# A change to a kernel

A Trainium2 kernel in Tile. Each change is traced through the code before it is run; then its result is given, and at the end why.

## The inputs

From the reference program:

~~~python
D_MODEL = 1024
BATCH = 1
SEQ = 1024
DEPTH = 1
N_HEADS = 8
N_KV_GROUPS = 2
GROUP_SIZE = N_HEADS // N_KV_GROUPS
HEAD_DIM = 64
NSA_WIDTH = N_HEADS * HEAD_DIM
KV_WIDTH = N_KV_GROUPS * HEAD_DIM
CMP_STRIDE = 16
CMP_BLOCK = 2 * CMP_STRIDE
CMP_HIDDEN = 256
SEL_BLOCK = 64
SEL_PER_CMP = SEL_BLOCK // CMP_STRIDE
N_SELECT = 16
WINDOW = 512
Q_BLOCK = 128
LRU_WIDTH = 512
LRU_BLOCKS = 8
LRU_BLOCK_DIM = LRU_WIDTH // LRU_BLOCKS
CONV_WIDTH = 4
LRU_C = 8.0
N_BUCKETS = 32
MAX_DISTANCE = 128
N_BRANCHES = 2
EPS = 1e-6
NEG = -1e30
FORCE_SCORE = 1e9
IN_SIZES = (NSA_WIDTH, 6 * KV_WIDTH, NSA_WIDTH, 3 * N_HEADS, LRU_WIDTH, LRU_WIDTH, N_BRANCHES * D_MODEL)
D_IN = NSA_WIDTH + 6 * KV_WIDTH + NSA_WIDTH + 3 * N_HEADS + LRU_WIDTH + LRU_WIDTH + N_BRANCHES * D_MODEL
kernel_name = "hybrid_nsa_rglru_gated_block"
_drawn_inputs = setup_inputs
def setup_inputs(seed: int = 0) -> dict:
    key = jax.random.key(seed)
    ks = jax.random.split(key, 24)
    nrm = lambda k, shape, s: jax.random.normal(k, shape, jnp.float32) * s
    u = jax.random.uniform(ks[17], (LRU_WIDTH,), jnp.float32, 0.9, 0.999)
    sig = u ** (1.0 / LRU_C)
    lru_lambda = jnp.log(sig) - jnp.log1p(-sig)
    return {
        "x": nrm(ks[0], (BATCH, SEQ, D_MODEL), 1.0),
        "norm_gain": 1.0 + nrm(ks[1], (D_MODEL,), 0.1),
        "w_in": nrm(ks[2], (D_MODEL, D_IN), D_MODEL ** -0.5),
        "q_norm_gain": 1.0 + nrm(ks[3], (HEAD_DIM,), 0.1),
        "k_norm_gain": 1.0 + nrm(ks[4], (3, HEAD_DIM), 0.1),
        "cmp_pe": nrm(ks[5], (2, CMP_BLOCK, HEAD_DIM), 0.5),
        "cmp_w1": nrm(ks[6], (2, CMP_BLOCK * HEAD_DIM, CMP_HIDDEN), (CMP_BLOCK * HEAD_DIM) ** -0.5),
        "cmp_b1": nrm(ks[7], (2, CMP_HIDDEN), 0.02),
        "cmp_w2": nrm(ks[8], (2, CMP_HIDDEN, HEAD_DIM), CMP_HIDDEN ** -0.5),
        "rel_bias": nrm(ks[9], (N_BUCKETS, N_HEADS), 0.5),
        "conv_w": nrm(ks[10], (CONV_WIDTH, LRU_WIDTH), CONV_WIDTH ** -0.5),
        "conv_b": nrm(ks[11], (LRU_WIDTH,), 0.02),
        "lru_wa": nrm(ks[12], (LRU_BLOCKS, LRU_BLOCK_DIM, LRU_BLOCK_DIM), LRU_BLOCK_DIM ** -0.5),
        "lru_ba": nrm(ks[13], (LRU_WIDTH,), 0.02),
        "lru_wx": nrm(ks[14], (LRU_BLOCKS, LRU_BLOCK_DIM, LRU_BLOCK_DIM), LRU_BLOCK_DIM ** -0.5),
        "lru_bx": nrm(ks[15], (LRU_WIDTH,), 0.02),
        "lru_lambda": lru_lambda,
        "w_proj_a": nrm(ks[18], (NSA_WIDTH, D_MODEL), NSA_WIDTH ** -0.5),
        "w_proj_b": nrm(ks[19], (LRU_WIDTH, D_MODEL), LRU_WIDTH ** -0.5),
        "w_out": nrm(ks[20], (D_MODEL, D_MODEL), D_MODEL ** -0.5),
    }
def setup_inputs(seed=0):
    import zlib
    import numpy as np
    out = dict(_drawn_inputs(seed))
    spreads = {}
    factors = {'q_norm_gain': 8.0,
     'k_norm_gain': 8.0,
     'cmp_b1': 8.0,
     'rel_bias': 3.438,
     'lru_ba': 64.0,
     'lru_bx': 43.839}
    for name, (base, spread) in spreads.items():
        noise = np.random.default_rng([zlib.crc32(name.encode()), seed]).standard_normal(out[name].shape)
        drawn = base * np.exp(spread * noise) if base else spread * noise
        out[name] = __import__('jax').numpy.asarray(drawn.astype(out[name].dtype))
    for name, factor in factors.items():
        out[name] = (out[name] * factor).astype(out[name].dtype)
    return out
~~~

## The kernel

This version passes the check below. Parts that the changes do not touch are left out, as marked.

~~~python
import itertools
from contextlib import ExitStack, contextmanager
import numpy as np
import concourse.bass as bass
import concourse.tile as tile
from concourse import mybir
from concourse.masks import make_identity
FT = mybir.dt.float32
FR = mybir.dt.float32r
AF = mybir.ActivationFunctionType
OP = mybir.AluOpType
AX = mybir.AxisListType
PSUM = bass.MemoryType.PSUM
DRAM = bass.MemoryType.DRAM
S = 1024
DM = 1024
NT = S // 128
NH = 8
HD = 64
EPS = 1e-6
NEG = -1e30
NF = 383
NB = 71
SMALL = (("gain", 8), ("kgain", 192), ("qgain", 64), ("w4", 128), ("lru_p", 32), ("cb1", 4), ("pe", 32))
NSMALL = sum(w for _, w in SMALL)
NROW = NF + 16 * NB
WTOK = 1048
NTILE = 9
NEV = 3
EARLY = 12
PB = (4, 2, 1, 2)
QB = ((0, 1, 0, 1, 0), (0, 1, 0, 1, 0))
FB = (0.5, 0.0, 0.5, 0.0, 0.3, 0, 0.7, 0.3, 0, 1.2, 0, 0.4, 0.0, 0.0, 0.2, 0, 0.4, 0, 0, 0.3, 0.3, 0.2, 0.8, 0, 0.4, 0, 0.2, 1.0, 1.5, 2.3, 0.3, 1.1)
BE = 1
SO = (1, 1)
FK = (0.76, 0.9, 0.55, 0.83, 0.85, 0.72, 0.76, 0.57, 0.97, 0.83, 1.48, 0.92, 1.82, 0.98, 4.13, 0.51, 1.1, 1.05, 0.77, 1.39, 1.4, 0.25, 0.33, 1.21, 1.1, 0.31, 2.28, 0.52, 1.99, 0.43, 2.43, 2.51)
F_Q = 9.66
QE = 0x77
RW = 1
LE = 1
IE = 0
ORD = "0c1c0c2c1c323"
YE = 0
JE = 15
UE = 15
C0 = 0
CE = 0
OFF = {(2, 1): 2560, (1, 1): 1536, (1, 0): 2560, (0, 1): 3584}
NPL = 3
XW = 5
PF = 1
NE = 15
FW = 256
LOWP = 0
KEEPP = 1
UPE = 0
DQ = 1
DO = 0
NSQ = 2
NEO = 1
NEP = 1
F_MIN = 1.0
LAT = 14.0
LOOK = 13
F_PREP = 1.24
F_JOB = 1.16
F_LEAD = 3.13
def f(ap):
    return ap.bitcast(FT)
def fr(ap):
    return ap.bitcast(FR)
def build(tc, A, out, dbg=None):
    with ExitStack() as ctx:
        _build(ctx, tc, A, out, dbg)
def _build(ctx, tc, A, out, dbg):
    nc = tc.nc
    dbg = dbg or {}
    V, C, G, T = nc.vector, nc.scalar, nc.gpsimd, nc.tensor
    EN = (G, V)
    dma = nc.sync.dma_start
    def dst(o, i):
        (dma, nc.gpsimd.dma_start, nc.scalar.dma_start)[DQ if tail else 0](o, i)
    def pool(name, bufs=1, space=None):
        st = ctx.enter_context(ExitStack())
        kw = {"space": space} if space else {}
        return st, st.enter_context(tc.tile_pool(name=name, bufs=bufs, **kw))
    _, K = pool("const")
    _, ST = pool("stream")
    _, PS = pool("psum", 1, PSUM)
    _, DR = pool("dram", 1, DRAM)
    @contextmanager
    def urgent(by):
        tc.cur_priority -= by
        yield
        tc.cur_priority += by
    def ps(name, bufs):
        return PS.tile([128, 512], FT, name=name, bufs=bufs)
    def ps_s():
        return ps("ps_s", PB[0])
    def ps_t():
        return ps("ps_t", PB[1])
    def ps_o():
        return ps("ps_o", PB[2])
    def ps_f(most):
        if tail:
            return next(tail[0])()[:, 0:most]
        return (ps("ps_f", PF) if PF else ps_s())[:, 0:min(most, FW)]
    def ps_5():
        return next(early)()
    def rotation():
        n = PB[0] + PF
        return itertools.cycle([(lambda: ps("ps_f", PF)) if k * PF // n != (k + 1) * PF // n else ps_s for k in range(n)])
    early = rotation()
    def ta(dt=FT):
        return K.tile([128, S], dt, name="t", bufs=NTILE)
    tail = []
    def te():
        if tail:
            return next(tail[1])
        return K.tile([128, 512], FT, name="ev", bufs=NEV)
    def te2(tag):
        return K.tile([128, 512], FT, name=tag, bufs={"eo": NEO, "ep": NEP}[tag])
    def t_st():
        return K.tile([128, 512], FT, name="st", bufs=4)
    def t_l(h, k):
        return K.tile([128, 4096], FR, name=("big_l0", "big_l1")[h]).rearrange("p (k n) -> p k n", k=k)
    def p_slc():
        return K.tile([128, 4 * WTOK], FT, name="p_slc", bufs=1)
    def p_win():
        return K.tile([128, 2560], FT, name="p_win", bufs=1)
    def mm3(o, lh, ll, rh, rl, first, last):
        T.matmul(o, lh, rh, start=first, stop=False)
        T.matmul(o, lh, rl, start=False, stop=False)
        T.matmul(o, ll, rh, start=False, stop=last)
    def wload(raw_ap):
        raw = ST.tile([128, WTOK], FT, name="w_raw", bufs=2)[:, :raw_ap.shape[-1]]
        dma(raw, raw_ap)
        return raw
    def wsplit(raw, k, into=None, E=None):
        if into is None:
            into = [ST.tile([128, WTOK], FR, name=n, bufs=2)[:, :raw.shape[-1]] for n in ("w_hi", "w_lo")]
        hi, lo = into
        C.activation(hi, raw, AF.Copy)
        (E or (V if tail else G)).tensor_tensor(out=lo, in0=raw, in1=f(hi), op=OP.subtract)
        return [x.rearrange("p (k n) -> p k n", k=k) for x in (hi, lo)]
    def wtile(raw_ap, k, into=None, E=None):
        return wsplit(wload(raw_ap), k, into, E)
    def rsq(o, ss, eps, p, w):
        G.tensor_scalar(out=o, in0=ss, scalar1=1.0, scalar2=eps, op0=OP.mult, op1=OP.add)
        G.tensor_tensor(out=o, in0=o, in1=nhalf[0:p, 0:w], op=OP.pow)
    ident_r = K.tile([128, 128], FR, name="ident_r")
# ... lines 152 to 156 left out
    small = K.tile([128, NSMALL], FT, name="small")
    part = {}
    c0 = 0
    for n_, w in SMALL:
# ... lines 161 to 163 left out
    hT_h = K.tile([128, 8, S], FR, name="big_h")
    hT_l = [t_l(h, 8) for h in range(2)]
    nhalf = K.tile([128, 8], FT, name="nhalf")
    V.memset(nhalf, -0.5)
    ssq = K.tile([128, 8], FT, name="ssq")
    rstd = K.tile([128, 8], FT, name="rstd")
    xt = [ta() for _ in range(NT)]
    for tb in range(4):
# ... lines 172 to 174 left out
    for tb in range(4, 8):
# ... lines 176 to 178 left out
    for half in range(2):
# ... lines 180 to 186 left out
        for kc in range(8):
# ... lines 188 to 194 left out
    kcT = K.tile([128, 2, 2, 64], FR, name="kcT")
    vcc = K.tile([128, 2, 2, 64], FR, name="vcc")
    V.tensor_scalar(out=part["kgain"], in0=part["kgain"], scalar1=HD ** 0.5, scalar2=None, op0=OP.mult)
# ... lines 198 to 200 left out
    cbias = K.tile([128, NH, 64], FT, name="cbias")
    bg = K.tile([128, 2, NT, 12], FT, name="bg")
    def chunk_half(o, wh, wl, half):
        t = slice(half * 512, (half + 1) * 512)
        for kc in range(8):
            mm3(o, wh[:, kc], wl[:, kc], hT_h[:, kc, t], hT_l[half][:, kc], kc == 0, kc == 7)
    def chunk(c):
        E = EN[(CE >> c) & 1]
        wh, wl = wsplit(first.pop(0), 8, None, E) if first else wtile(A["w_in"][c], 8, None, E)
        s = []
        for half in range(2):
            s.append(ps_5())
            chunk_half(s[half], wh, wl, half)
        return s
    rows_t = DR.tile([NH, NROW], FT, name="rows")
    rows = rows_t[:, :]
    rel = K.tile([32, NH], FT, name="rel")
    dma(rel, A["rel"])
    for c0 in range(0, NROW, 512):
# ... lines 220 to 226 left out
        V.tensor_tensor(out=neg, in0=o[0:NH, :w], in1=neg, op=OP.add)
# ... lines 228 to 232 left out
    gw = K.tile([128, 2, S], FR, name="bias")
# ... lines 234 to 239 left out
    V.tensor_tensor(out=gw_l, in0=gw_raw, in1=f(gw_h), op=OP.subtract)
    cb1 = part["cb1"].rearrange("p (j h) -> p j h", j=2)
    pe = part["pe"].rearrange("p (j l) -> p j l", j=2)
    y = K.tile([128, 8, 4], FT, name="spt")
    V.tensor_scalar(out=y[:, 0], in0=lam, scalar1=-1.0, scalar2=None, op0=OP.mult)
    V.tensor_tensor(out=y[:, 1], in0=lam, in1=y[:, 0], op=OP.min)
    C.activation(y[:, 2], y[:, 1], AF.Exp)
    V.tensor_scalar(out=y[:, 3], in0=y[:, 2], scalar1=2.0, scalar2=None, op0=OP.add)
    V.reciprocal(y[:, 3], y[:, 3])
    V.tensor_tensor(out=y[:, 3], in0=y[:, 3], in1=y[:, 2], op=OP.mult)
    V.tensor_tensor(out=y[:, 4], in0=y[:, 3], in1=y[:, 3], op=OP.mult)
    V.memset(y[:, 5], 1.0 / 19)
    for n in (17, 15, 13, 11, 9, 7, 5, 3, 1):
        V.tensor_tensor(out=y[:, 5], in0=y[:, 5], in1=y[:, 4], op=OP.mult)
        V.tensor_scalar(out=y[:, 5], in0=y[:, 5], scalar1=1.0 / n, scalar2=None, op0=OP.add)
    V.tensor_tensor(out=y[:, 5], in0=y[:, 5], in1=y[:, 3], op=OP.mult)
    V.tensor_scalar(out=y[:, 6], in0=y[:, 0], scalar1=0.0, scalar2=0.5, op0=OP.max, op1=OP.mult)
    V.tensor_tensor(out=y[:, 5], in0=y[:, 5], in1=y[:, 6], op=OP.add)
    m4sp = K.tile([128, 4], FT, name="m4sp")
    V.tensor_scalar(out=m4sp, in0=y[:, 5], scalar1=-8.0, scalar2=None, op0=OP.mult)
    yb = DR.tile([4, 128, S], FT, name="yb")
    def lru(n):
        s = chunk(2 * n)
        u = ta()
        for half in range(2):
# ... lines 265 to 278 left out
        si = K.tile([128, 2, 64 + S], FT, name="kTs", bufs=1)
        sg, i = si[:, 0, :S], si[:, 1, :S]
        for half in range(2):
# ... lines 282 to 294 left out
        C.activation(a, r, AF.Tanh, scale=sc)
        C.activation(q, a, AF.Sqrt, scale=-1.0)
# ... lines 297 to 301 left out
        V.scalar_tensor_tensor(out=a, in0=a, scalar=1.0, in1=r, op0=OP.add, op1=OP.mult)
        V.scalar_tensor_tensor(out=q, in0=q, scalar=2.0, in1=r, op0=OP.mult, op1=OP.mult)
        EN[IE].tensor_tensor(out=i, in0=i, in1=uc, op=OP.mult)
        EN[JE >> n & 1].tensor_tensor(out=i, in0=i, in1=q, op=OP.mult)
        V.tensor_tensor_scan(out=q, data0=a, data1=i, initial=0.0, op0=OP.mult, op1=OP.add)
# ... lines 307 to 309 left out
    def compress():
# ... lines 311 to 317 left out
        for j in range(2):
# ... lines 319 to 331 left out
            for q in range(8):
                t = te() if q % 2 else K.tile([128, 512], FT, name=("ph", "pl")[q // 2 % 2], bufs=(2, NPL)[q // 2 % 2])
# ... lines 334 to 383 left out
    bias = K.tile([128, NH, 256], FT, name="bias")
    for q in range(2):
        raw = ta().rearrange("p (h j) -> p h j", h=4)
        dma(raw, bass.AP(tensor=rows.tensor, offset=rows.offset + 4 * q * NROW, ap=[[1, 128], [NROW, 4], [1, 256]]))
        V.tensor_copy(bias[:, q * 4:(q + 1) * 4], raw[:, :, ::-1])
    raw = ta()[:, 0:512].rearrange("p (h j) -> p h j", h=8)
# ... lines 390 to 394 left out
    kTs = K.tile([128, 2, 64 + S], FR, name="kTs", bufs=1)
    kT = [[kTs[:, hl, 64:] for hl in range(2)], [ta(FR) for _ in range(2)]]
    vv = [ta(FR).rearrange("p (t a d) -> p t a d", t=8, a=2) for _ in range(2)]
    qkv1 = DR.tile([NT, 128, 512], FT, name="qkv1")
    def qkv(g):
        big = fr(p_slc())
        raw = [wload(A["w_tok"][g, k]) for k in range(2)]
        if RW >> g & 1:
            win = p_win()
            for k in range(2):
                raw.append(win[:, k * WTOK:(k + 1) * WTOK])
                dma(raw[2 + k], A["w_tok"][g, 2 + k])
        ws = []
        for k in range(4):
            into = [big[:, c * WTOK:(c + 1) * WTOK] for c in (2 * k - 4, 2 * k - 3)] if k > 1 else None
            if k == len(raw):
                raw.append(wload(A["w_tok"][g, k]))
            ws.append(wsplit(raw[k], 2, into, EN[(QE >> (4 * g + k)) & 1]))
        for tb in range(NT - 1, -1, -1):
            o = [ps_5(), ps_5()]
            t = slice(tb * 128, (tb + 1) * 128)
            tl = slice(tb % 4 * 128, (tb % 4 + 1) * 128)
            for kc in range(8):
                wh, wl = ws[kc // 2]
                for j in range(2):
                    c = slice(j * 262, (j + 1) * 262)
                    mm3(o[j][:, 0:262], hT_h[:, kc, t], hT_l[tb // 4][:, kc, tl], wh[:, kc % 2, c], wl[:, kc % 2, c],
                        kc == 0, kc == 7)
                if kc < 7:
                    yield 0.655
            e = te()
            with urgent(UPE if g else 0):
                C.activation(e[:, 0:262], o[0][:, 0:262], AF.Copy)
                C.activation(e[:, 262:512], o[1][:, 0:250], AF.Copy)
                (V.tensor_copy if BE else C.copy)(bg[:, g, tb], o[1][:, 250:262])
            if g:
                dma(qkv1[tb], e)
            else:
                preps.append(prep(0, tb, e))
                todo.add(tb)
            yield 0.655
        C.activation(bg[:, g], bg[:, g], AF.Tanh, scale=0.5)
        V.tensor_scalar(out=bg[:, g], in0=bg[:, g], scalar1=0.5, scalar2=0.5, op0=OP.mult, op1=OP.add)
    preps = []
    todo = set()
    def prep_stage():
        if preps:
            try:
                next(preps[0])
            except StopIteration:
                preps.pop(0)
    def prep(g, tb, e=None):
        if e is None:
            e = te2("ep")
            dma(e, qkv1[tb])
            yield
        tk = slice(tb * 128, (tb + 1) * 128)
        ev = e[:, 0:384].rearrange("p (n d) -> p n d", n=6)
        sq = K.tile([128, 6, 64], FT, name="sq", bufs=NSQ)
        C.activation(sq, ev, AF.Square)
        ss = K.tile([128, 6], FT, name="ss", bufs=2)
        V.tensor_reduce(out=ss, in_=sq, op=OP.add, axis=AX.X)
        rsq(ss, ss, HD * EPS, 128, 6)
        yield
        V.tensor_tensor(out=sq, in0=ev, in1=ss[:, :, None].to_broadcast([128, 6, 64]), op=OP.mult)
        G.tensor_tensor(out=sq[:, 0:4], in0=sq[:, 0:4], in1=gq[:, None, :].to_broadcast([128, 4, 64]), op=OP.mult)
        G.tensor_tensor(out=sq[:, 4:6], in0=sq[:, 4:6], in1=kgain[:, 1:3], op=OP.mult)
        yield
        st = K.tile([128, 4, 2, 64], FR, name="st", bufs=4)
        C.activation(st[:, :, 0], sq[:, 0:4], AF.Copy)
        V.tensor_tensor(out=st[:, :, 1], in0=sq[:, 0:4], in1=f(st[:, :, 0]), op=OP.subtract)
        s2 = K.tile([128, 2, 2, 2, 64], FR, name="st", bufs=4)
        y2 = sq[:, 4:6, None, :].to_broadcast([128, 2, 2, 64])
        C.activation(s2[:, :, 0], y2, AF.Copy)
        V.tensor_tensor(out=s2[:, :, 1], in0=y2, in1=f(s2[:, :, 0]), op=OP.subtract)
        ev = e[:, 384:512].rearrange("p (b d) -> p b d", b=2)
        for b in range(2):
            C.activation(vv[b][:, tb, 0], ev[:, b], AF.Copy)
            G.tensor_tensor(out=vv[b][:, tb, 1], in0=ev[:, b], in1=f(vv[b][:, tb, 0]), op=OP.subtract)
        yield
        pt = ps_t()
        for h in range(4):
            T.transpose(fr(pt[:, h * 128:(h + 1) * 128]), st[:, h].rearrange("p a d -> p (a d)"), ident_r)
        for h in range(4):
            (V.tensor_copy if h % 2 else C.copy)(qT[h][:, tk], pt[:, h * 128:(h + 1) * 128])
        yield
        pt = ps_t()
        for b in range(2):
            for hl in range(2):
                T.transpose(fr(pt[:, (b * 2 + hl) * 128:(b * 2 + hl + 1) * 128]),
                            s2[:, b, hl].rearrange("p a d -> p (a d)"), ident_r)
        for b in range(2):
            for hl in range(2):
                (V.tensor_copy if hl else C.copy)(kT[b][hl][:, tk],
                                                  pt[:, (b * 2 + hl) * 128:(b * 2 + hl + 1) * 128])
        todo.discard(tb)
        yield
    ga = DR.tile([8, 128, S], FT, name="ga")
    gb = DR.tile([8, 128, S], FT, name="gb")
    gn = DR.tile([4, 128, S], FT, name="gn")
    yo = DR.tile([NH, 64, S], FT, name="yo")
    mb = DR.tile([8, 128, S], FT, name="mb")
    room = {}
    def scores(g, i, br, st):
# ... lines 499 to 501 left out
        lead = 0 if br else 64
        if br and i > 2:
            p, off = p_win(), 0
        else:
            if br == 0 and i > 3:
                room[g] = p_slc()
            p, off = room[g], OFF.get((i, br), 0)
        p = p[:, off:off + 4 * n].rearrange("p (h k) -> p h k", h=4)
        w = lead + n
        cuts = [0, w] if w <= 512 else [0, min(512, w - 256), w] if w <= 1024 else [0, lead, lead + n // 2, w]
        if not br:
            pc = K.tile([128, 4, 64], FT, name="pc", bufs=1)
            mc = K.tile([128, 4, 4], FT, name="mxc", bufs=2)
# ... lines 515 to 517 left out
            if i == NT - 1:
                C.activation(kTs[:, :, 0:64], f(kcT[:, g]), AF.Copy)
        def job(h):
            hh = g * 4 + h
            mx = K.tile([128, 12], FT, name="mx", bufs=6)
            m = 0
            part = []
            for c0, c1 in zip(cuts, cuts[1:]):
                s = ps_s()[:, 0:c1 - c0]
                for hl in range(2):
                    rhs = kT[1][hl][:, b0 * 128 + c0:b0 * 128 + c1] if br else kTs[:, hl, c0:c1]
                    T.matmul(s, qT[h][:, i * 128:(i + 1) * 128], rhs, start=(hl == 0), stop=(hl == 1))
                cc = 0
                if c0 < lead:
                    cs = s[:, 0:nc_]
                    V.tensor_tensor_reduce(out=cs, in0=cs, in1=cbias[:, hh, 64 - nc_:], scale=1.0, scalar=-3e38,
                                           op0=OP.add, op1=OP.max, accum_out=mc[:, 0, h:h + 1])
                    V.tensor_scalar(out=mc[:, 0, h:h + 1], in0=mc[:, 0, h:h + 1], scalar1=-1.0, scalar2=1e29,
                                    op0=OP.mult, op1=OP.min)
                    C.activation(pc[:, h, 0:nc_], cs, AF.Exp, bias=mc[:, 0, h:h + 1], accum_out=mc[:, 1, h:h + 1])
                    cc = lead
                k0, k1 = c0 + cc - lead, c1 - lead
                if k0 == k1:
                    continue
                part.append((s[:, cc:], k0, k1))
                if br == 1 and i >= 4 and k0 == 0:
                    sv = s[:, 0:128]
                    V.tensor_tensor_reduce(out=sv, in0=sv, in1=w4, scale=1.0, scalar=-3e38, op0=OP.add, op1=OP.max,
                                           accum_out=mx[:, m:m + 1])
                    m += 1
# ... lines 548 to 554 left out
                if k0 < k1:
                    sv = s[:, cc:]
                    V.tensor_tensor_reduce(out=sv, in0=sv, in1=bias[:, hh, 256 - (n - k0):256 - (n - k1)], scale=1.0,
                                           scalar=-3e38, op0=OP.add, op1=OP.max, accum_out=mx[:, m:m + 1])
                    m += 1
            V.tensor_reduce(out=mx[:, 6:7], in_=mx[:, 0:m], op=OP.max, axis=AX.X, negate=True)
            for j, (sv, k0, k1) in enumerate(part):
                C.activation(p[:, h, k0:k1], sv, AF.Exp, bias=mx[:, 6:7], accum_out=mx[:, 7 + j:8 + j])
            if len(part) > 1:
                V.tensor_tensor(out=mx[:, 7:8], in0=mx[:, 7:8], in1=mx[:, 8:9], op=OP.add)
            V.reciprocal(mx[:, 9:10], mx[:, 7:8])
            G.tensor_scalar(out=p[:, h], in0=p[:, h], scalar1=mx[:, 9:10],
                            scalar2=bg[:, g, i, 4 * (br + 1) + h:4 * (br + 1) + h + 1], op0=OP.mult, op1=OP.mult)
            if h == 3 and not br:
                V.tensor_scalar(out=mc[:, 1], in0=mc[:, 1], scalar1=1e-30, scalar2=None, op0=OP.max)
                V.reciprocal(mc[:, 2], mc[:, 1])
# ... lines 571 to 574 left out
    def tr(p, c0):
        pt = ps_t()
        for h in range(4):
            ins = T.transpose(pt[:, h * 128:(h + 1) * 128], p[h][:, c0:c0 + 128], ident)
        marks.append(ins.ins)
        ph = K.tile([128, 512], FR, name="ph", bufs=2)
        pl = K.tile([128, 512], FR, name="pl", bufs=NPL)
        C.activation(ph, pt, AF.Copy)
        V.tensor_tensor(out=pl, in0=pt, in1=f(ph), op=OP.subtract)
        return ph, pl
    def tr_c(pc):
        pt = ps_t()
        for q in range(2):
            ins = T.transpose(pt[:, q * 128:(q + 1) * 128], pc[:, 2 * q:2 * q + 2].rearrange("p h c -> p (h c)"), ident)
        marks.append(ins.ins)
        ph = K.tile([128, 512], FR, name="ph", bufs=2)
        pv_ = ph.rearrange("p (q h t) -> p q h t", q=2, h=2)
        for h in range(2):
            src = pt[64 * h:64 * h + 64, 0:256].rearrange("p (q t) -> p q t", q=2)
            C.activation(pv_[0:64, :, h], src, AF.Copy)
            V.tensor_tensor(out=pv_[64:128, :, h], in0=src, in1=f(pv_[0:64, :, h]), op=OP.subtract)
        return ph
    def pv(o, pp, v, first):
        vf = v.rearrange("p a d -> p (a d)")
        T.matmul(o, vf, pp[0], start=first, stop=False)
        T.matmul(o, vf, pp[1], start=False, stop=False)
    def pv_c(o, ph, v):
        T.matmul(o, v.rearrange("p a d -> p (a d)"), ph, start=False, stop=True)
    def finish(g, i, o):
        e = te2("eo")[0:64]
        C.activation(e, o[0:64], AF.Copy)
        V.tensor_tensor(out=e, in0=o[64:128], in1=e, op=OP.add)
        dma(yo[4 * g:4 * g + 4, :, i * 128:(i + 1) * 128].rearrange("h d t -> d h t"),
            e.rearrange("d (h t) -> d h t", h=4))
        finished.add((g, i))
        if g == 0:
            preps.append(prep(1, i))
            todo.add(i)
    def units(g):
        for i in range(NT - 1, -1, -1):
            st = {}
            def acc(i=i, st=st):
                if "o" not in st:
                    st["o"] = ps_o()
                return st["o"]
            def step(p, kb, b0, br, acc=acc):
                pp = tr(p, (kb - b0) * 128)
                return lambda: pv(acc(), pp, vv[br][:, kb], br == 1 and kb == b0)
            def last(i=i, st=st, acc=acc):
                ph = tr_c(st["pc"])
                def go():
                    pv_c(acc(), ph, vcc[:, g])
                    finish(g, i, st["o"])
                return go
            for br in (1, 0):
                b0 = max(0, i - 4) if br else 0
                def jobs(i=i, br=br, st=st):
                    st[br], js = scores(g, i, br, st)
                    return js
                steps = [lambda kb=kb, b0=b0, br=br, st=st, step=step: step(st[br], kb, b0, br)
                         for kb in range(b0, i + 1)]
                if not br:
                    steps.append(last)
                yield jobs, steps
    mT = {}
    def gated(half, y1):
        tk = slice(half * 512, (half + 1) * 512)
        ya = []
        for kc in range(4):
            yt, gt = te(), t_st()
            dma(yt, yo[2 * kc:2 * kc + 2, :, tk].rearrange("h d t -> (h d) t"))
            dma(gt, gn[kc, :, tk])
            V.scalar_tensor_tensor(out=yt, in0=yt, scalar=0.5, in1=gt, op0=OP.mult, op1=OP.mult)
            C.activation(gt, gt, AF.Tanh, scale=0.5)
            V.scalar_tensor_tensor(out=yt, in0=gt, scalar=1.0, in1=yt, op0=OP.add, op1=OP.mult)
            y2 = y1[:, kc] if y1 is not None else ta(FR)
            C.activation(y2[:, 0:512], yt, AF.Copy)
            V.tensor_tensor(out=y2[:, 512:], in0=yt, in1=f(y2[:, 0:512]), op=OP.subtract)
            ya.append(y2)
        return ya
    def merge(half, pa, m1, ya):
        tk = slice(half * 512, (half + 1) * 512)
        for m in range(8):
            gt, bt = te(), t_st()
            dma(gt, ga[m, :, tk])
            dma(bt, mb[m, :, tk])
            wh, wl = pa[m // 2]
            c = slice((m % 2) * 128, (m % 2 + 1) * 128)
            q = 0
            while q < 512:
                s = ps_f(512 - q)
                w = s.shape[-1]
                for kc in range(4):
                    mm3(s, wh[:, kc, c], wl[:, kc, c], ya[kc][:, q:q + w], ya[kc][:, 512 + q:512 + q + w],
                        kc == 0, kc == 3)
                    if kc < 3:
                        yield w * 0.00126
                tq = slice(q, q + w)
                with urgent(UPE):
                    V.scalar_tensor_tensor(out=gt[:, tq], in0=gt[:, tq], scalar=1.0, in1=s, op0=OP.add, op1=OP.mult)
                q += w
                if q < 512:
                    yield w * 0.00126
            (V if tail else G).tensor_tensor(out=gt, in0=gt, in1=bt, op=OP.add)
            mt = m1[:, m] if m1 is not None else ta(FR)
            C.activation(mt[:, 0:512], gt, AF.Copy, scale=0.5)
            V.scalar_tensor_tensor(out=mt[:, 512:], in0=gt, scalar=0.5, in1=f(mt[:, 0:512]),
                                   op0=OP.mult, op1=OP.subtract)
            mT[half, m] = mt
            yield w * 0.00126
    def side_work():
        seq = [("b", m) for m in range(8)] + [("n", m) for m in range(4)] + [("a", m) for m in range(8)]
        src = [(A["w_in"][{"b": 10, "n": 18, "a": 22}[k] + m], 8) for k, m in seq]
        src += [(A["w_pb"][t], 4) for t in range(4)]
        raw = [wload(src[k][0]) for k in range(2)]
        ws = {}
        def more():
            c = len(ws)
            if c < len(src):
                ws[c] = wsplit(raw.pop(0), src[c][1])
            if c + 2 < len(src):
                raw.append(wload(src[c + 2][0]))
        more()
        more()
        order = [(c, h) for c in range(18) for h in range(2)] + [(c, h) for h in range(2) for c in (18, 19)]
        for c, half in order:
            kind, m = seq[c]
            wh, wl = ws[c]
            e = te()
            q = 0
            while q < 512:
                o = ps_f(512 - q)
                w = o.shape[-1]
                t = slice(half * 512 + q, half * 512 + q + w)
                tl, eq = slice(q, q + w), e[:, q:q + w]
                for kc in range(8):
                    mm3(o, wh[:, kc], wl[:, kc], hT_h[:, kc, t], hT_l[half][:, kc, tl], kc == 0, kc == 7)
                    if kc < 7:
                        yield w * 0.00126
                with urgent(UPE):
                    if kind != "n":
                        C.activation(eq, o, AF.Tanh, scale=0.5)
                    elif (NE >> m) & 1:
                        V.tensor_copy(eq, o)
                    else:
                        C.activation(eq, o, AF.Copy)
                q += w
                yield w * 0.00126
            t = slice(half * 512, (half + 1) * 512)
            dma({"a": ga, "b": gb, "n": gn}[kind][m, :, t], e)
            if half:
                more()
            if (c, half) == (18, 0):
                yt = [t_st() for _ in range(4)]
                for kc in range(4):
                    dma(yt[kc], yb[kc, :, 0:512])
                y2 = ta().rearrange("p (k n) -> p k n", k=2)
                for kc in range(2):
                    dma(y2[:, kc], yb[kc, :, 512:])
        yb2 = []
        for half in range(2):
            yb2.append(t_l(half, 8))
            if half:
                yt = [y2[:, 0], y2[:, 1], t_st(), t_st()]
                for kc in range(2, 4):
                    dma(yt[kc], yb[kc, :, 512:])
            for kc in range(4):
                C.activation(yb2[half][:, kc], yt[kc], AF.Copy)
                V.tensor_tensor(out=yb2[half][:, 4 + kc], in0=yt[kc], in1=f(yb2[half][:, kc]), op=OP.subtract)
        for t4 in range(4):
            wh, wl = ws[20 + t4]
            for half in range(2):
                tk = slice(half * 512, (half + 1) * 512)
                for m in (2 * t4, 2 * t4 + 1):
                    c = slice((m % 2) * 128, (m % 2 + 1) * 128)
                    g_ = te()
                    dma(g_, gb[m, :, tk])
                    q = 0
                    while q < 512:
                        s = ps_f(512 - q)
                        w = s.shape[-1]
                        tq = slice(q, q + w)
                        for kc in range(4):
                            mm3(s, wh[:, kc, c], wl[:, kc, c], yb2[half][:, kc, tq], yb2[half][:, 4 + kc, tq],
                                kc == 0, kc == 3)
                            if kc < 3:
                                yield w * 0.00126
                        with urgent(UPE):
                            V.scalar_tensor_tensor(out=g_[:, tq], in0=g_[:, tq], scalar=1.0, in1=s,
                                                   op0=OP.add, op1=OP.mult)
                        q += w
                        yield w * 0.00126
                    dst(mb[m, :, tk], g_)
            more()
        d2 = [t_l(0, 4), t_l(1, 4)]
        for t in range(4):
            into = None if t < 2 else [d2[1][:, 2 * t - 4], d2[1][:, 2 * t - 3]]
            pa.append(wtile(A["w_pa"][t], 4, into))
        while (1, 4) not in finished:
            yield 0.0
        yield from merge(1, pa, K.tile([128, 8, S], FR, name="big_h"), gated_y.get(1) or gated(1, d2[0]))
    for _ in qkv(0):
        prep_stage()
    qkv1_ = qkv(1)
    next(qkv1_)
    pa = []
    gated_y = {}
    finished = set()
    marks = []
    side = itertools.chain(qkv1_, side_work())
    owed = [0.0]
    def fill(us):
        owed[0] += us
        while owed[0] > 0:
            p0 = tc.cur_priority
            tc.cur_priority = p0 + LOWP
            if LOOK and len(marks) >= LOOK:
                with tc.issue_after(marks[-LOOK]):
                    d = next(side, None)
            else:
                d = next(side, None)
            tc.cur_priority = p0 + (tc.cur_priority - p0 - LOWP if KEEPP else 0)
            if not d:
# ... lines 798 to 800 left out
    def attention():
        late = []
        def drain():
            if late:
                late.pop(0)()
        def prepare(*tbs):
            while any(x in tbs for x in todo):
                prep_stage()
                fill(F_PREP)
# ... lines 810 to 817 left out
            j()
            fill(F_Q)
        for k, (g, jobs, steps) in enumerate(seq):
            if k == n:
                drain()
                prepare(*range(NT))
            more = []
            if k == 1:
                prepare(*range(NT))
                for _ in qkv1_:
                    pass
                for j in jobs():
                    j()
                    fill(F_JOB)
                fill(F_LEAD)
            for a in ahead[k]:
                if a == n:
                    prepare(3, 4, 5, 6, 7)
                more += seq[a][1]()
            m = len(steps)
            per = (FK[k] if FK else max(F_MIN, LAT / m - 1.32)) if k else F_Q
            at = [min(m - 1, int(j * (m - 1) / max(1, len(more)))) for j in range(len(more))]
            if k > 1:
                fill(FB[k])
            for q, st in enumerate(steps):
                pvk = st()
                js = [more[j] for j in range(len(more)) if at[j] == q]
                for j in js:
                    j()
                    fill(per / len(js))
                if not js:
                    fill(per)
                drain()
                late.append(pvk)
                prep_stage()
        drain()
        wo0.extend(out_weights(0))
        r1 = K.tile([128, 4, 512], FT, name="bias")
        r2 = K.tile([128, 2, 64 + S], FT, name="kTs", bufs=1)
        ring = [r1[:, k] for k in range(4)] + [r2[:, a, c:c + 512] for a in range(2) for c in (0, 512)]
        tail.extend([itertools.cycle([ps_s] * PB[0]), itertools.cycle(ring)])
        if not pa:
            gated_y[1] = gated(1, None)
        gated_y[0] = gated(0, None)
        for _ in side:
            pass
        for _ in merge(0, pa, None, gated_y[0]):
            pass
    def out_weights(nh):
        if nh == 0:
            ws, ww = fr(p_slc()), fr(p_win())
            wo = [(w[:, k * 1024:k * 1024 + 512], w[:, k * 1024 + 512:(k + 1) * 1024])
                  for w, n_ in ((ws, 4), (ww, 2)) for k in range(n_)]
            wo += [[K.tile([128, 512], FR, name=n_, bufs={"ph": 2, "pl": NPL}[n_]) for n_ in ("ph", "pl")] for _ in range(2)]
        else:
            w = [t_l(0, 8), t_l(1, 8)]
            wo = [(w[k // 4][:, k % 4], w[k // 4][:, 4 + k % 4]) for k in range(8)]
        for kp in range(4):
            raw = wload(A["w_out"][nh, kp])
            for k in range(2):
                r = raw[:, k * 512:(k + 1) * 512]
                wh, wl = wo[2 * kp + k]
                C.activation(wh, r, AF.Copy)
                V.tensor_tensor(out=wl, in0=r, in1=f(wh), op=OP.subtract)
        return wo
    wo0 = []
    if True:
        attention()
    if True:
        for nh in range(2):
            c = slice(nh * 512, (nh + 1) * 512)
            wo = wo0 if nh == 0 else out_weights(1)
            for tb in (4, 5, 6, 7, 0, 1, 2, 3):
                t = slice(tb * 128, (tb + 1) * 128)
                xt = te2(("eo", "ep")[tb % 2]) if tb % 4 < 2 else te()
                dma(xt, A["x"][t, c])
                s = ps_t()
                w = 512 if (nh, tb) != (1, 3) else 256
                for c0 in range(0, 512, w):
                    d = slice(c0, c0 + w)
                    for kc in range(8):
                        mt = mT[tb // 4, kc]
                        th = slice((tb % 4) * 128, (tb % 4 + 1) * 128)
                        tl = slice(512 + (tb % 4) * 128, 512 + (tb % 4 + 1) * 128)
                        mm3(s[:, d], mt[:, th], mt[:, tl], wo[kc][0][:, d], wo[kc][1][:, d], kc == 0, kc == 7)
                    V.tensor_tensor(out=xt[:, d], in0=s[:, d], in1=xt[:, d], op=OP.add)
                    (dma, nc.gpsimd.dma_start, nc.scalar.dma_start)[DO](out[t, nh * 512 + c0:nh * 512 + c0 + w], xt[:, d])
    if "yo" in dbg:
        dma(dbg["yo"], yo)
def _bucket_table():
    d = np.concatenate([np.arange(NF) - 127,
                        (16 * np.arange(NB)[None, :] + np.arange(16)[:, None] - 143).reshape(-1)])
    n = np.maximum(d, 0)
    nf = np.maximum(n, 1).astype(np.float32)
    large = 16 + (np.log(nf / np.float32(16)) / np.float32(np.log(8.0)) * np.float32(16)).astype(np.int32)
    large = np.minimum(large, 31)
    b = np.where(n < 16, n, large)
    hot = np.zeros((32, NROW), np.float32)
    hot[b, np.arange(NROW)] = 1.0
    hot[31] -= 1.0
    hot[:, d < 0] = 0.0
    neg = np.where(d < 0, np.float32(NEG), np.float32(0)).astype(np.float32)
    return hot, np.ascontiguousarray(np.broadcast_to(neg, (NH, NROW)))
def layout(I):
    c = np.ascontiguousarray
    w = I["w_in"]
    o = {"u": 1816, "kc": 512, "vc": 640, "gl": 2328, "gb": 3864, "gn": 1280, "ga": 2840}
    cols = []
    def rng(a, n):
        return list(range(a, a + n))
    for i in range(4):
        cols += [rng(o["u"] + 128 * i, 128), rng(o["gl"] + 128 * i, 128)]
    for a, n in (("kc", 2), ("gb", 8), ("gn", 4), ("ga", 8)):
        cols += [rng(o[a] + 128 * i, 128) for i in range(n)]
    L = {"x": c(I["x"][0])}
    L["w_in"] = c(np.stack([w[:, q].reshape(8, 128, 128).transpose(1, 0, 2).reshape(128, 1024) for q in cols]))
    tok = []
    for g in range(2):
        q = rng(256 * g, 256) + rng(768 + 64 * g, 64) + rng(1024 + 64 * g, 64) + rng(896 + 64 * g, 64) \
            + rng(1152 + 64 * g, 64) + [1792 + 8 * b + 4 * g + h for b in range(3) for h in range(4)]
        tok.append(w[:, q].reshape(4, 2, 128, 524).transpose(0, 2, 1, 3).reshape(4, 128, 1048))
    L["w_tok"] = c(np.array(tok))
    L["gain"] = c(I["norm_gain"].reshape(8, 128).T)
# ... lines 941 to 950 left out
    L["w_pa"], L["w_pb"] = proj(I["w_proj_a"]), proj(I["w_proj_b"])
    L["w_out"] = c(I["w_out"].reshape(4, 2, 128, 2, 512).transpose(3, 0, 2, 1, 4).reshape(2, 4, 128, 1024))
    L["hot"], L["neg"] = _bucket_table()
    L["w4"] = np.where(np.arange(128)[None, :] <= np.arange(128)[:, None], np.float32(NEG), np.float32(0)).astype(np.float32)
# ... lines 955 to 959 left out
def kernel(**inputs):
    import concourse.bacc as _bacc
    from concourse.bass_utils import run_bass_kernel_spmd as _run
    L = layout({k: np.asarray(v) for k, v in inputs.items()})
    nc = _bacc.Bacc("TRN2", target_bir_lowering=False, num_devices=1)
    arrays, args = {}, {}
    for name, a in L.items():
        arrays[f"in_{name}"] = a
        args[name] = nc.dram_tensor(f"in_{name}", a.shape, mybir.dt.from_np(a.dtype), kind="ExternalInput").ap()
    out = nc.dram_tensor("out_0", (S, DM), FT, kind="ExternalOutput").ap()
    with tile.TileContext(nc, schedule_with_timeline_sim=True) as tc:
        build(tc, args, out)
    r = _run(nc, [arrays], core_ids=[0])
    return r.results[0]["out_0"].reshape(1, S, DM)
~~~

## The check

Each version is built for the chip and then run in the instruction-level simulator with its race detector on. The run must end, and the outputs must be finite and agree with the reference within bounds. A version can fail by a data race, a semaphore race, a deadlock, NaN or inf, wrong values, a read of memory that it has not written, or a refusal by the build. The simulator fills memory that was never written with NaN and refuses most reads of bytes that still belong to an earlier tile. Tile gives a tile its slot at its first write; tiles of one tag take their slots in the order in which the code first writes them, while other ready work may be reordered; a deadlock over slots is found when the kernel is built.

## Change 1, to the kernel above

~~~diff
--- before.py
+++ after.py
@@ -652,7 +652,12 @@
             V.tensor_tensor(out=y2[:, 512:], in0=yt, in1=f(y2[:, 0:512]), op=OP.subtract)
             ya.append(y2)
         return ya
+    def parts_of(o, i, scale):
+        C.activation(o[:, 0:512], i, AF.Copy, scale=scale)
+        V.scalar_tensor_tensor(out=o[:, 512:], in0=i, scalar=scale, in1=f(o[:, 0:512]), op0=OP.mult, op1=OP.subtract)
     def merge(half, pa, m1, ya):
+        if half:
+            a10 = [K.tile([128, 512], FT, name="ev", bufs=NEV) for _ in range(3)] + [te2("ep")]
         tk = slice(half * 512, (half + 1) * 512)
         for m in range(8):
             gt, bt = te(), t_st()
@@ -675,12 +680,17 @@
                 q += w
                 if q < 512:
                     yield w * 0.00126
-            (V if tail else G).tensor_tensor(out=gt, in0=gt, in1=bt, op=OP.add)
+            E = V if tail else G
             mt = m1[:, m] if m1 is not None else ta(FR)
-            C.activation(mt[:, 0:512], gt, AF.Copy, scale=0.5)
-            V.scalar_tensor_tensor(out=mt[:, 512:], in0=gt, scalar=0.5, in1=f(mt[:, 0:512]),
-                                   op0=OP.mult, op1=OP.subtract)
             mT[half, m] = mt
+            if half and m < 4:
+                E.tensor_tensor(out=a10[m], in0=gt, in1=bt, op=OP.add)
+            else:
+                E.tensor_tensor(out=gt, in0=gt, in1=bt, op=OP.add)
+                parts_of(mt, gt, 0.5)
+            if half and m > 3:
+                E.tensor_tensor(out=gt, in0=gt, in1=a10[m - 4], op=OP.add)
+                parts_of(mT[half, m - 4], gt, 0.5)
             yield w * 0.00126
     def side_work():
         seq = [("b", m) for m in range(8)] + [("n", m) for m in range(4)] + [("a", m) for m in range(8)]
@@ -851,7 +861,7 @@
                 late.append(pvk)
                 prep_stage()
         drain()
-        wo0.extend(out_weights(0))
+        wo.update(zip(("T4", "T1"), sums_a()))
         r1 = K.tile([128, 4, 512], FT, name="bias")
         r2 = K.tile([128, 2, 64 + S], FT, name="kTs", bufs=1)
         ring = [r1[:, k] for k in range(4)] + [r2[:, a, c:c + 512] for a in range(2) for c in (0, 512)]
@@ -863,45 +873,138 @@
             pass
         for _ in merge(0, pa, None, gated_y[0]):
             pass
-    def out_weights(nh):
-        if nh == 0:
-            ws, ww = fr(p_slc()), fr(p_win())
-            wo = [(w[:, k * 1024:k * 1024 + 512], w[:, k * 1024 + 512:(k + 1) * 1024])
-                  for w, n_ in ((ws, 4), (ww, 2)) for k in range(n_)]
-            wo += [[K.tile([128, 512], FR, name=n_, bufs={"ph": 2, "pl": NPL}[n_]) for n_ in ("ph", "pl")] for _ in range(2)]
-        else:
-            w = [t_l(0, 8), t_l(1, 8)]
-            wo = [(w[k // 4][:, k % 4], w[k // 4][:, 4 + k % 4]) for k in range(8)]
-        for kp in range(4):
-            raw = wload(A["w_out"][nh, kp])
-            for k in range(2):
-                r = raw[:, k * 512:(k + 1) * 512]
-                wh, wl = wo[2 * kp + k]
-                C.activation(wh, r, AF.Copy)
-                V.tensor_tensor(out=wl, in0=r, in1=f(wh), op=OP.subtract)
-        return wo
-    wo0 = []
-    if True:
-        attention()
-    if True:
-        for nh in range(2):
-            c = slice(nh * 512, (nh + 1) * 512)
-            wo = wo0 if nh == 0 else out_weights(1)
-            for tb in (4, 5, 6, 7, 0, 1, 2, 3):
-                t = slice(tb * 128, (tb + 1) * 128)
-                xt = te2(("eo", "ep")[tb % 2]) if tb % 4 < 2 else te()
-                dma(xt, A["x"][t, c])
-                s = ps_t()
-                w = 512 if (nh, tb) != (1, 3) else 256
-                for c0 in range(0, 512, w):
-                    d = slice(c0, c0 + w)
-                    for kc in range(8):
-                        mt = mT[tb // 4, kc]
-                        th = slice((tb % 4) * 128, (tb % 4 + 1) * 128)
-                        tl = slice(512 + (tb % 4) * 128, 512 + (tb % 4 + 1) * 128)
-                        mm3(s[:, d], mt[:, th], mt[:, tl], wo[kc][0][:, d], wo[kc][1][:, d], kc == 0, kc == 7)
-                    V.tensor_tensor(out=xt[:, d], in0=s[:, d], in1=xt[:, d], op=OP.add)
-                    (dma, nc.gpsimd.dma_start, nc.scalar.dma_start)[DO](out[t, nh * 512 + c0:nh * 512 + c0 + w], xt[:, d])
+    wo = {}
+    def room_a():
+        ws, ww = fr(p_slc()), fr(p_win())
+        w = [(x[:, k * 1024:k * 1024 + 512], x[:, k * 1024 + 512:(k + 1) * 1024]) for x, n_ in ((ws, 4), (ww, 2)) for k in range(n_)]
+        w += [[K.tile([128, 512], FR, name=n_, bufs={"ph": 2, "pl": NPL}[n_]) for n_ in ("ph", "pl")] for _ in range(2)]
+        return w[0:4], w[4:8]
+    def room_b(h):
+        w = t_l(h, 8)
+        return [(w[:, k], w[:, 4 + k]) for k in range(4)]
+    def w_raw(kh, nh, kp):
+        return wload(A["w_out"][nh, 2 * kh + kp])
+    def w_parts(o, raw, E=None):
+        for k in range(2):
+            r = raw[:, k * 512:(k + 1) * 512]
+            C.activation(o[k][0], r, AF.Copy)
+            (E or V).tensor_tensor(out=o[k][1], in0=r, in1=f(o[k][0]), op=OP.subtract)
+    def sums_a():
+        t4, t1 = room_a()
+        for kp in range(2):
+            r = slice(2 * kp, 2 * kp + 2)
+            b00, b01 = w_raw(0, 0, kp), w_raw(0, 1, kp)
+            G.tensor_tensor(out=b01, in0=b01, in1=b00, op=OP.subtract)
+            w_parts(t1[r], b01)
+            b11 = w_raw(1, 1, kp)
+            G.tensor_tensor(out=b11, in0=b11, in1=b01, op=OP.subtract)
+            b10 = w_raw(1, 0, kp)
+            G.tensor_tensor(out=b10, in0=b10, in1=b11, op=OP.subtract)
+            w_parts(t4[r], b10)
+        return t4, t1
+    def sums_b():
+        t2, t3 = room_a()
+        for kp in range(2):
+            r = slice(2 * kp, 2 * kp + 2)
+            b01, b11 = w_raw(0, 1, kp), w_raw(1, 1, kp)
+            G.tensor_tensor(out=b11, in0=b11, in1=b01, op=OP.subtract)
+            w_parts(t3[r], b11)
+            b00 = w_raw(0, 0, kp)
+            G.tensor_tensor(out=b00, in0=b00, in1=b11, op=OP.add)
+            w_parts(t2[r], b00)
+        return t2, t3
+    def quarter(h, kh, nh):
+        o = room_b(h)
+        for kp in range(2):
+            w_parts(o[2 * kp:2 * kp + 2], w_raw(kh, nh, kp))
+        return o
+    def last_projection():
+        banks = itertools.cycle([ps_t, ps_s, ps_s, ps_t, ps_s, ps_s])
+        S1, A11 = [[mT[1, k + c] for k in range(4)] for c in (0, 4)]
+        A00, A01 = [[mT[0, k + c] for k in range(4)] for c in (0, 4)]
+        def prod(a, b, j, c=slice(0, 512), s=None):
+            s = next(banks)() if s is None else s
+            th, tl = slice(j * 128, (j + 1) * 128), slice(512 + j * 128, 512 + (j + 1) * 128)
+            for k in range(4):
+                mm3(s[:, c], a[k][:, th], a[k][:, tl], b[k][0][:, c], b[k][1][:, c], k == 0, k == 3)
+            return s
+        def hold(n_):
+            t = [f(ST.tile([128, WTOK], FR, name=n_, bufs=2)) for _ in range(2)]
+            return [t[j // 2][:, j % 2 * 512:(j % 2 + 1) * 512] for j in range(4)]
+        def rows_of(ap, mh, nh, j):
+            return ap[mh * 512 + j * 128:mh * 512 + (j + 1) * 128, nh * 512:(nh + 1) * 512]
+        def x_of(o, mh, nh):
+            for j in range(4):
+                dma(o[j], rows_of(A["x"], mh, nh, j))
+            return o
+        hi, lo = slice(0, 512), slice(512, 1024)
+        wo["B00"] = quarter(0, 0, 0)
+        S2f = []
+        for k in range(4):
+            t = K.tile([128, 512], FT, name="ev", bufs=NEV) if k < NEV else te2("eo")
+            V.tensor_tensor(out=t, in0=f(S1[k][:, hi]), in1=f(A00[k][:, hi]), op=OP.subtract)
+            V.tensor_tensor(out=t, in0=t, in1=f(A00[k][:, lo]), op=OP.subtract)
+            V.tensor_tensor(out=t, in0=t, in1=f(S1[k][:, lo]), op=OP.add)
+            S2f.append(t)
+        def less(a, k):
+            t = t_st()
+            G.tensor_tensor(out=t, in0=f(a[:, hi]), in1=S2f[k], op=OP.subtract)
+            G.tensor_tensor(out=t, in0=t, in1=f(a[:, lo]), op=OP.add)
+            return t
+        d = x_of([te() for _ in range(4)], 1, 0)
+        for j in range(4):
+            s = prod(A11, wo["T4"], j)
+            V.tensor_tensor(out=d[j], in0=s, in1=d[j], op=OP.add)
+        wo["B10"] = quarter(1, 1, 0)
+        e = [te() for _ in range(4)]
+        for j in range(4):
+            s = prod(S1, wo["T1"], j)
+            C.activation(e[j], s, AF.Copy)
+        for k in range(4):
+            parts_of(A11[k], less(A11[k], k), 1.0)
+        for k in range(4):
+            parts_of(S1[k], S2f[k], 1.0)
+        S3, S2 = A11, S1
+        wo["T2"], wo["T3"] = sums_b()
+        u = hold("w_hi")
+        xt = x_of(hold("w_lo"), 0, 0)
+        for j in range(4):
+            s = prod(A00, wo["B00"], j)
+            C.activation(u[j], s, AF.Copy)
+            G.tensor_tensor(out=xt[j], in0=xt[j], in1=u[j], op=OP.add)
+        S4 = []
+        for k in range(4):
+            S4.append(ta(FR))
+            parts_of(S4[k], less(A01[k], k), 1.0)
+        for j in range(4):
+            s = prod(A01, wo["B10"], j)
+            V.tensor_tensor(out=xt[j], in0=s, in1=xt[j], op=OP.add)
+            dst(rows_of(out, 0, 0, j), xt[j])
+        wo["B11"] = quarter(0, 1, 1)
+        xt = x_of(hold("w_lo"), 1, 1)
+        for j in range(4):
+            s = prod(S2, wo["T2"], j)
+            V.tensor_tensor(out=u[j], in0=s, in1=u[j], op=OP.add)
+            for t, o in ((d, d), (e, e), (xt, xt)):
+                G.tensor_tensor(out=o[j], in0=t[j], in1=(e if t is xt else u)[j], op=OP.add)
+        for j in range(4):
+            s = prod(S3, wo["T3"], j)
+            for t, nh in ((d, 0), (xt, 1)):
+                V.tensor_tensor(out=t[j], in0=s, in1=t[j], op=OP.add)
+                dst(rows_of(out, 1, nh, j), t[j])
+        xt = x_of(hold("w_lo"), 0, 1)
+        for j in range(4):
+            G.tensor_tensor(out=xt[j], in0=xt[j], in1=e[j], op=OP.add)
+        for j in range(4):
+            s = next(banks)()
+            w = 512 if j < 3 else 256
+            for c0 in range(0, 512, w):
+                c = slice(c0, c0 + w)
+                prod(S4, wo["B11"], j, c, s)
+                V.tensor_tensor(out=xt[j][:, c], in0=s[:, c], in1=xt[j][:, c], op=OP.add)
+                dma(rows_of(out, 0, 1, j)[:, c], xt[j][:, c])
+    attention()
+    last_projection()
     if "yo" in dbg:
         dma(dbg["yo"], yo)
 def _bucket_table():
~~~

### Trace

1. Hunks in order.
 - `parts_of` is new: it writes a hi and a lo half through C and V.
 - `merge` gains `a10` (three `ev` tiles and one `ep`). For half 1, `mT[1,0..3]` now holds a sum.
 - `attention` calls `sums_a()` in place of `out_weights(0)`.
 - `out_weights` and the closing loop go. In their place come `room_a`, `room_b`, `w_raw`, `w_parts`, `sums_a`, `sums_b`, `quarter` and `last_projection`. These touch tags `p_slc`, `p_win`, `ph`, `pl`, `big_l0/1`, `w_raw`, `w_hi`, `w_lo`, `ev`, `eo`, `st`, `t`, the te ring, and banks `ps_t` and `ps_s`.

2. Algebra of the stationary side. In merge(1), m<4 stores `a10[m] = gt+bt`, which is 2·A10. For m=4..7, `parts_of(mt, gt, 0.5)` gives A11. Then `gt + a10[m-4]` scaled by 0.5 gives S1 = A10+A11 in `mT[1,m-4]`. In `last_projection`, S2f = S1.hi − A00.hi − A00.lo + S1.lo = S1−A00. `less(a)` = a.hi − S2f + a.lo, so A11 becomes A11−S2 = A00−A10 = S3, and A01 becomes S4 = A01−S2.

3. Algebra of the weight side. `sums_a`: b01−b00 = T1; b11−b01 (b01 is already T1) = T2; b10−T2 = −T4, stored as "T4". `sums_b`: b11−b01 = T3; b00+T3 = B00+B11−B01 = T2. `quarter(1,1,0)` loads `A["w_out"][0, 2+kp]` = B10, and `quarter(0,1,1)` gives B11.

4. Outputs.
 - d = x10 + A11·(−T4), then += U2, then += P7. That is C10 = P1+P6+P7−P4.
 - e = P5, then += u gives P5+U2.
 - xt(1,1) = x + e + P7 = C11.
 - xt(0,0) = x + P1 + P2, where `xt[j] + u[j]` on G is issued before V adds P6 into u.
 - xt(0,1) = x + e + S4·B11 = C01.
 The Strassen–Winograd identities hold. In the three-way G loop, d and e are updated before xt, and `t is xt` picks the updated e. Row and column indices in `rows_of` cover all four quadrants once each. Every operand keeps a hi and a lo part, so the extra rounding from the sums stays near fp32 level.

5. Can `a10` starve `ev` (NEV=3)? If merge(1) ran with `tail` empty, `gt = te()` would also be an `ev`. At m=2, a10[0], a10[1] and gt fill the three slots, and a10[2], which reads gt, could never be placed. So the question is when merge(1) starts.

6. Supply before merge. In `side_work`, 40 (chunk, half) pairs × 512·0.00126·8 = 5.16 give 206, and 16 w_pb blocks × 2.58 give 41. With about 42 from qkv1 the total is near 290. Demand, taking units in the printed order of `units(0)` then `units(1)`: k=0 takes 5×9.66 = 48, and the jobs before it plausibly 4×9.66 = 39. k=1 takes 8.1+4.6+3.1 = 16. k=2..15 add about 57, and k=16..31 add about 84. Leftover prep stages at 1.24 add perhaps 20. That is near 265, of which qkv1 takes 42, leaving about 223 for `side_work` against its 247. Part of attention and fill is left out, so this is an estimate. It also fits `if not pa: gated_y[1] = gated(1, None)`.

7. A correction on margin: 223 against 247 is about 24 short, not 65. Reaching merge pre-tail would still need those 24, so merge(1) falls in `for _ in side`, after `tail.extend`. There te() yields ring slices, and `a10` has `ev` to itself. An `ev` still in use by the suspended generator is released by its own DMA.

8. `sums_a` and `w_raw` (bufs 2). `side_work` may still hold two prefetched raws. b00 and b01 are live together, so both must be split first. Those splits need the `w_hi`/`w_lo` slots of earlier chunks, whose matmuls need no newer load, so they can run. By step 6 the generator is near the w_pb loop, where few raws remain. Inside `sums_a`, b11 takes b00's slot after b01−b00, and b10 takes b01's slot after b11−b01. Two are live at every moment. `sums_b` rotates the same way.

9. `room_a` tiles. T1 uses p_win and the two ph/pl pairs, T4 uses p_slc. The first call follows `drain()`, so attention's readers are issued. In `sums_b` T3 takes p_win, ph and pl after S1·T1, and T2 takes p_slc after A11·T4. Both products come earlier in the code, so releases do not wait on later work.

10. Tag `t` (NTILE=9) in merge(0): four `gated_y[0]` plus eight mT[0] is 12. mT[0,5] waits, but the matmuls of m=5..7 need only banks (`ps_s` has 4) and ring slices. They finish, free the ya tiles, and the rest follow. Afterwards eight are live. S4[0] takes the ninth, and S4[1..3] take A00 slots, whose last readers (S2f and A00·B00) are already issued.

11. Other slots.
 - The ring has 8 slices; d and e use exactly 8, and no later te() appears.
 - S2f takes `ev`×3, free after m=6 of merge(1), and `eo`, free after the last `finish`. It lives until S4; nothing later asks for either tag.
 - `t_st` (4) serves `less` one k at a time.
 - `hold("w_hi")` takes both slots after pa[0] and pa[1] end with merge(0).
 - The three `hold("w_lo")` sets succeed one another after their output DMAs.
 - `room_b(0)` is reused by B11 after A00·B00. `big_l1` for B10 follows pa[2..3].

12. In-place overwrites. `parts_of(A11[k], less(...))` writes `big_h` slices after P4 read them, and `parts_of(S1[k], S2f[k])` after P5. Both are same-tile accesses that Tile orders. No mT[1] slice is read before its write: `mT[half, m] = mt` only names m<4, and the write comes at m+4.

13. Legality. G touches only SBUF: u is filled from PSUM by C before G adds it. Each V add of a product has one PSUM input, `s`. Matmul operands are FR tiles, or `fr` views of `p_slc` and `p_win`, written by `parts_of` or `w_parts`. The Trainium skill's PSUM page limits a matmul output to one bank of 512 fp32 and says `first_mm` clears written-bits, not data. So in the last j, the second 256-column group in the bank leaves the first group's finished data intact. `banks` uses PB's two `ps_t` and four `ps_s`. No new tag or larger tile adds space.

14. Names. `wo` and `sums_a` are bound before `attention()` is called, and `parts_of` before `merge` runs. `e`, `d`, `hi`, `lo` are local, and `f` is not shadowed.

15. Weighing. No wrong term, unwritten read or slot cycle was found. The riskiest new access is `a10` in `ev`, closed by `tail.extend(...)` preceding `for _ in side`; the residual risk is the estimate in steps 6 and 7. The forecast is that the version passes.

Verdict before the run: it passes the check (chance of passing: 85 in 100).

### Result

The version passed the check.

## Why change 1 passed

A near version deadlocked:

~~~text
DeadlockException: Deadlock detected!
Tile st_9363 (needed by I-9365, InstDMACopy from kernel.py::665) is waiting for a slot of tag 'st' (without tag= or offset=, a tile's tag is its name) of pool 'const' (bufs=4); all of that tag's slots are held by st_9291, st_9309, st_9327, st_9345.
Tile p_win_9290 (needed by I-9308, InstTensorTensor from kernel.py::687) is waiting for a slot of tag 'p_win' (without tag= or offset=, a tile's tag is its name) of pool 'const' (bufs=1); all of that tag's slots are held by p_win_8955.
[cut]
~~~

From that version to this one:

~~~diff
--- before.py
+++ after.py
@@ -658,5 +658,5 @@
     def merge(half, pa, m1, ya):
         if half:
-            a10 = p_win()
+            a10 = [K.tile([128, 512], FT, name="ev", bufs=NEV) for _ in range(3)] + [te2("ep")]
         tk = slice(half * 512, (half + 1) * 512)
         for m in range(8):
@@ -685,10 +685,10 @@
             mT[half, m] = mt
             if half and m < 4:
-                E.tensor_tensor(out=a10[:, m * 512:(m + 1) * 512], in0=gt, in1=bt, op=OP.add)
+                E.tensor_tensor(out=a10[m], in0=gt, in1=bt, op=OP.add)
             else:
                 E.tensor_tensor(out=gt, in0=gt, in1=bt, op=OP.add)
                 parts_of(mt, gt, 0.5)
             if half and m > 3:
-                E.tensor_tensor(out=gt, in0=gt, in1=a10[:, (m - 4) * 512:(m - 3) * 512], op=OP.add)
+                E.tensor_tensor(out=gt, in0=gt, in1=a10[m - 4], op=OP.add)
                 parts_of(mT[half, m - 4], gt, 0.5)
             yield w * 0.00126
~~~

`a10` most easily breaks over where it lives. Its first write at m=0 (`E.tensor_tensor(out=a10[m], ...)`) needs a slot before `mT[1,0..3]` can become S1, so no holder of that slot may wait on S1. Now it takes three `ev` slots and `te2("ep")`. After `tail.extend(...)`, `te()` yields ring slices, so `gt` claims no `ev`; earlier `ev` and `ep` users need nothing from merge(1).

The near version had `a10 = p_win()`, bufs=1. `sums_a()` runs earlier and puts half of T1 in `p_win`. Once built, T1 is read only by `prod(S1, wo["T1"], j)`, and S1 needs merge(1), which needs `a10`.

The message shows `p_win_9290` (needed by I-9308, an InstTensorTensor) waiting for `p_win_8955`. By the hunk headers, its line 687 is the add into `a10`, and `st_9291` follows `p_win_9290` directly, so `te()` made no `ev` tile between them and `tail` was already filled. `sums_a()` comes just before `tail.extend(...)`, so the holder is T1. Line 665 is `dma(bt, ...)`: the four held `st` tiles are `bt` of m=0..3, each waiting for its add, and `st_9363` is `bt` of m=4. The build stopped, so nothing reached a chip.

The deciding rule is in the code and the message: one `p_win` slot cannot serve a tile whose release needs the tile that waits. The passing version still puts T1 in `p_win`; `a10` outside that tag protects it.

The trace in hindsight. The forecast was right. Steps 5 to 7 decided it: three `ev` slots suffice only if merge(1) runs with `tail` filled. Recounted, 40·5.16 = 206, 16·2.58 = 41, k=2..15 gives 57, k=16..31 gives 84. Steps 6 and 7 rest on the left-out parts of `attention` and `fill` and on guesses for the opening jobs and prep stages. The pass settles that doubt as far as the slots go, since merge(1) reaching m=2 before `tail` would starve `a10[2]`. Step 9 has T1 in `p_win` until S1·T1, which is the fact that sank the near version, though the trace does not use it to explain why `a10` avoids that tag. The pass also settles the slot rotations of steps 8, 10 and 11 at build.

To carry over. When a new tile that holds partial results takes an existing tag, list who holds the tag's slots at its first write, and check that not every slot is held by a tile released only by work that needs the new tile.
